# Splitting head 0's query projection, key scores and first top-k of the PEER stage into two halves across the tensor, scalar and vector engines

A Trainium2 kernel in raw Bass, reviewed for correctness before it was run.

## The reference

~~~python
import math
import jax, jax.numpy as jnp
from jax import lax
import numpy as np
D_MODEL = 2048
BATCH = 1
SEQ = 256
DEPTH = 1
CHUNK = 64
SB_HEADS = 8
SB_HEAD_DIM = 128
SB_WIDTH = SB_HEADS * SB_HEAD_DIM
SB_QBLOCK = 128
HG_HEADS = 8
HG_KEY_DIM = 128
HG_VAL_DIM = 128
HG_WIDTH = HG_HEADS * HG_KEY_DIM
HG_VWIDTH = HG_HEADS * HG_VAL_DIM
RMS_EPS = 1e-6
PEER_HEADS = 8
PEER_HALF = 128
PEER_QDIM = 2 * PEER_HALF
N_KEYS = 128
N_EXPERTS = N_KEYS * N_KEYS
PEER_TOPK = 16
PEER_TOKBLOCK = 128
DEEPNORM_ALPHA = (2.0 * DEPTH) ** 0.25
DEEPNORM_BETA = (8.0 * DEPTH) ** -0.25
LN_EPS = 1e-5
IN_SIZES = (SB_WIDTH, SB_WIDTH, SB_WIDTH,
            HG_WIDTH, HG_WIDTH, HG_VWIDTH, HG_VWIDTH,
            D_MODEL, D_MODEL)
IN_OFFSETS = tuple(int(v) for v in np.cumsum(IN_SIZES)[:-1])
D_IN = int(sum(IN_SIZES))
kernel_name = "hybrid_sb_hgrn2_peer_deepnorm_block"
def layer_norm(x, g, b):
    xf = x.astype(jnp.float32)
    mu = jnp.mean(xf, axis=-1, keepdims=True)
    var = jnp.mean(jnp.square(xf - mu), axis=-1, keepdims=True)
    y = (xf - mu) * lax.rsqrt(var + LN_EPS) * g.astype(jnp.float32) + b.astype(jnp.float32)
    return y.astype(x.dtype)
def split_heads(t, n_heads):
    bsz, seq, _ = t.shape
    return t.reshape(bsz, seq, n_heads, -1).transpose(0, 2, 1, 3)
def merge_heads(t):
    bsz, nh, seq, d = t.shape
    return t.transpose(0, 2, 1, 3).reshape(bsz, seq, nh * d)
def stick_breaking_attention(q, k, v):
    seq = q.shape[2]
    scale = 1.0 / math.sqrt(q.shape[-1])
    outs = []
    for blk in range(seq // SB_QBLOCK):
        start = blk * SB_QBLOCK
        end = start + SB_QBLOCK
        z = jnp.einsum('bhqd,bhkd->bhqk', q[:, :, start:end], k[:, :, :end]) * scale
        t_pos = start + jnp.arange(SB_QBLOCK)
        s_pos = jnp.arange(end)
        mask = s_pos[None, :] < t_pos[:, None]
        log_1mb = jnp.where(mask, jax.nn.log_sigmoid(-z), 0.0)
        tail = lax.cumsum(log_1mb, axis=3, reverse=True) - log_1mb
        w = jnp.where(mask, jnp.exp(jax.nn.log_sigmoid(z) + tail), 0.0)
        outs.append(jnp.einsum('bhqk,bhkd->bhqd', w, v[:, :, :end]))
    return jnp.concatenate(outs, axis=2)
def hgrn2_chunk_scan(q, k, log_f, v):
    bsz, nh, seq, dk = q.shape
    dv = v.shape[-1]
    nc = seq // CHUNK
    def to_chunks(t):
        return t.reshape(bsz, nh, nc, CHUNK, t.shape[-1]).transpose(2, 0, 1, 3, 4)
    causal = jnp.tril(jnp.ones((CHUNK, CHUNK), dtype=bool))
    def step(state, inp):
        qc, kc, lfc, vc = inp
        b = jnp.cumsum(lfc, axis=2)
        diff = b[:, :, :, None, :] - b[:, :, None, :, :]
        decay = jnp.exp(jnp.where(causal[:, :, None], diff, -jnp.inf))
        scores = jnp.einsum('bhtd,bhsd,bhtsd->bhts', qc, kc, decay)
        o = (jnp.einsum('bhts,bhse->bhte', scores, vc)
             + jnp.einsum('bhtd,bhde->bhte', qc * jnp.exp(b), state))
        b_last = b[:, :, -1:, :]
        new_state = (jnp.exp(b_last[:, :, 0, :])[..., None] * state
                     + jnp.einsum('bhsd,bhse->bhde', kc * jnp.exp(b_last - b), vc))
        return new_state, o
    init = jnp.zeros((bsz, nh, dk, dv), jnp.float32)
    _, o = lax.scan(step, init, (to_chunks(q), to_chunks(k), to_chunks(log_f), to_chunks(v)))
    return o.transpose(1, 2, 0, 3, 4).reshape(bsz, nh, seq, dv)
def hybrid_mixer(h, w_in, lower_bound, hg_norm_g, w_branch_a, w_branch_b, w_out):
    f32 = jnp.float32
    proj = h @ w_in
    sb_q, sb_k, sb_v, hg_q, hg_f, hg_i, hg_g, gate_a, gate_b = jnp.split(proj, IN_OFFSETS, axis=-1)
    a_out = stick_breaking_attention(split_heads(sb_q, SB_HEADS).astype(f32),
                                     split_heads(sb_k, SB_HEADS).astype(f32),
                                     split_heads(sb_v, SB_HEADS).astype(f32))
    a_out = merge_heads(a_out).astype(h.dtype)
    lb = lower_bound.astype(f32).reshape(HG_HEADS, 1, HG_KEY_DIM)
    fgate = lb + (1.0 - lb) * jax.nn.sigmoid(split_heads(hg_f, HG_HEADS).astype(f32))
    o = hgrn2_chunk_scan(split_heads(hg_q, HG_HEADS).astype(f32), 1.0 - fgate, jnp.log(fgate),
                         split_heads(hg_i, HG_HEADS).astype(f32))
    o = o * lax.rsqrt(jnp.mean(jnp.square(o), axis=-1, keepdims=True) + RMS_EPS)
    b_out = (merge_heads(o) * hg_norm_g.astype(f32)
             * jax.nn.silu(hg_g.astype(f32))).astype(h.dtype)
    merged = jax.nn.sigmoid(gate_a) * (a_out @ w_branch_a) + jax.nn.sigmoid(gate_b) * (b_out @ w_branch_b)
    return merged @ w_out
def peer_ffn(h, w_q, sub_keys, u_tab, v_tab):
    bsz, seq, d = h.shape
    n_tok = bsz * seq
    hf = h.reshape(n_tok, d)
    q = (hf @ w_q).reshape(n_tok, PEER_HEADS, 2, PEER_HALF).astype(jnp.float32)
    half_scores = jnp.einsum('thpd,hpnd->thpn', q, sub_keys.astype(jnp.float32))
    s_top, i_top = lax.top_k(half_scores, PEER_TOPK)
    cand = (s_top[:, :, 0, :, None] + s_top[:, :, 1, None, :]).reshape(n_tok, PEER_HEADS, -1)
    cand_idx = (i_top[:, :, 0, :, None] * N_KEYS + i_top[:, :, 1, None, :]).reshape(n_tok, PEER_HEADS, -1)
    best, pos = lax.top_k(cand, PEER_TOPK)
    expert_idx = jnp.take_along_axis(cand_idx, pos, axis=-1)
    gates = jax.nn.softmax(best, axis=-1).astype(h.dtype)
    n_blk = n_tok // PEER_TOKBLOCK
    def block(args):
        xb, ib, gb = args
        act = jnp.einsum('td,thkd->thk', xb, u_tab[ib])
        w = gb * jax.nn.gelu(act, approximate=False)
        return jnp.einsum('thk,thkd->td', w, v_tab[ib])
    out = lax.map(block, (hf.reshape(n_blk, PEER_TOKBLOCK, d),
                          expert_idx.reshape(n_blk, PEER_TOKBLOCK, PEER_HEADS, PEER_TOPK),
                          gates.reshape(n_blk, PEER_TOKBLOCK, PEER_HEADS, PEER_TOPK)))
    return out.reshape(bsz, seq, d)
def setup_inputs(seed: int = 0) -> dict:
    key = jax.random.key(seed)
    ks = jax.random.split(key, 20)
    def nrm(k, shape, scale):
        return jax.random.normal(k, shape, jnp.float32) * scale
    L = DEPTH
    return {
        "x": nrm(ks[0], (BATCH, SEQ, D_MODEL), 1.0),
        "c": nrm(ks[1], (BATCH, D_MODEL), 1.0),
        "w_ada": nrm(ks[2], (L, D_MODEL, 6 * D_MODEL), 0.5 * D_MODEL ** -0.5),
        "b_ada": nrm(ks[3], (L, 6 * D_MODEL), 0.01),
        "w_in": nrm(ks[4], (L, D_MODEL, D_IN), D_MODEL ** -0.5),
        "hg_lb_logits": nrm(ks[5], (DEPTH + 1, HG_WIDTH), 0.1),
        "hg_norm_g": 1.0 + nrm(ks[6], (L, HG_VWIDTH), 0.02),
        "w_branch_a": nrm(ks[7], (L, SB_WIDTH, D_MODEL), SB_WIDTH ** -0.5),
        "w_branch_b": nrm(ks[8], (L, HG_VWIDTH, D_MODEL), HG_VWIDTH ** -0.5),
        "w_out": nrm(ks[9], (L, D_MODEL, D_MODEL), DEEPNORM_BETA * D_MODEL ** -0.5),
        "ln1_g": 1.0 + nrm(ks[10], (L, D_MODEL), 0.02),
        "ln1_b": nrm(ks[11], (L, D_MODEL), 0.02),
        "peer_wq": nrm(ks[12], (L, D_MODEL, PEER_HEADS * PEER_QDIM), D_MODEL ** -0.5),
        "peer_subkeys": nrm(ks[13], (L, PEER_HEADS, 2, N_KEYS, PEER_HALF), PEER_HALF ** -0.5),
        "peer_u": nrm(ks[14], (L, N_EXPERTS, D_MODEL), D_MODEL ** -0.5),
        "peer_v": nrm(ks[15], (L, N_EXPERTS, D_MODEL), DEEPNORM_BETA),
        "ln2_g": 1.0 + nrm(ks[16], (L, D_MODEL), 0.02),
        "ln2_b": nrm(ks[17], (L, D_MODEL), 0.02),
    }
def reference(x, c, w_ada, b_ada, w_in, hg_lb_logits, hg_norm_g, w_branch_a, w_branch_b, w_out,
              ln1_g, ln1_b, peer_wq, peer_subkeys, peer_u, peer_v, ln2_g, ln2_b):
    lower_bounds = jnp.cumsum(jax.nn.softmax(hg_lb_logits.astype(jnp.float32), axis=0), axis=0)
    cond = jax.nn.silu(c)
    for layer in range(DEPTH):
        mod = cond @ w_ada[layer] + b_ada[layer]
        shift1, scale1, gate1, shift2, scale2, gate2 = [m[:, None, :] for m in jnp.split(mod, 6, axis=-1)]
        h = x * (1.0 + scale1) + shift1
        y = hybrid_mixer(h, w_in[layer], lower_bounds[layer], hg_norm_g[layer],
                         w_branch_a[layer], w_branch_b[layer], w_out[layer])
        x = layer_norm(DEEPNORM_ALPHA * x + (1.0 + gate1) * y, ln1_g[layer], ln1_b[layer])
        h = x * (1.0 + scale2) + shift2
        y = peer_ffn(h, peer_wq[layer], peer_subkeys[layer], peer_u[layer], peer_v[layer])
        x = layer_norm(DEEPNORM_ALPHA * x + (1.0 + gate2) * y, ln2_g[layer], ln2_b[layer])
    return x
_drawn_inputs = setup_inputs
def setup_inputs(seed=0):
    import zlib
    import numpy as np
    out = dict(_drawn_inputs(seed))
    spreads = {}
    factors = {'hg_norm_g': 3.181, 'ln2_g': 2.899, 'ln2_b': 2.826}
    for name, (base, spread) in spreads.items():
        noise = np.random.default_rng([zlib.crc32(name.encode()), seed]).standard_normal(out[name].shape)
        drawn = base * np.exp(spread * noise) if base else spread * noise
        out[name] = __import__('jax').numpy.asarray(drawn.astype(out[name].dtype))
    for name, factor in factors.items():
        out[name] = (out[name] * factor).astype(out[name].dtype)
    return out
~~~

## The kernel before

This version passed the check below.

Parts that the change does not touch are left out, as marked.

~~~python
import itertools
import math
from contextlib import ExitStack, contextmanager
import numpy as np
import concourse.bass as bass
from concourse import mybir
F32 = mybir.dt.float32
U32 = mybir.dt.uint32
ALU = mybir.AluOpType
ACT = mybir.ActivationFunctionType
AX_X = mybir.AxisListType.X
ds = bass.ds
P = 128
TOKENS = 256
BLOCKS = TOKENS // P
D_MODEL = 2048
KT = D_MODEL // P
HEADS = 8
HEAD_DIM = 128
COLS = 256
PAIRS = HEADS * HEAD_DIM // COLS
CHUNK = KT * COLS
BRANCH_KT = HEADS * HEAD_DIM // P
LEVELS = 7
ADA_COLS = 4096
TOPK = 16
SLOTS = HEADS * TOPK
N_KEYS = 128
U_RING, V_RING = 5, 5
DENSE = 32
FIRST_DENSE = N_KEYS - DENSE
GATHERED = FIRST_DENSE * N_KEYS
BATCH = 512 // DENSE
BATCHES = TOKENS // BATCH
MASKS = 8
QUADS = 4
GROUP = P // QUADS
QCOLS = D_MODEL // QUADS
ALPHA = 2.0 ** 0.25
LN_EPS = 1e-5
RMS_EPS = 1e-6
Z_SCALE = 1.0 / math.sqrt(HEAD_DIM)
LOWEST = -3.0e38
EARLY_PAIRS = 3
EARLY_TILES = EARLY_PAIRS * 2 * COLS // P
EARLY_STEPS = KT // 2
MOD_COLS = 4 * P
V_BANKS, V_SLOTS, V_TURNS = (7, 2, 2, 2), (0, 1, 2, 2), (0, 0, 0, 1)
# ... lines 49 to 51 left out
GATES = D_MODEL // COLS
OUT0 = GATE0 + 3 * GATES
QUERY0 = OUT0 + D_MODEL // COLS
N_CHUNKS = QUERY0 + D_MODEL // COLS
C_IDENT = 0
C_ONES = C_IDENT + P
C_LATER = C_ONES + P
C_BEFORE = C_LATER + P
C_LEVELS = C_BEFORE + 3 * P
C_IOTA = C_LEVELS + 8 * P
C_SAME = C_IOTA + N_KEYS
C_MEAN = C_SAME + GROUP
C_END = C_MEAN + P
# ... lines 65 to 104 left out
def block_kernel(nc, consts, x_rows, x_t, cond_cols, ada_early, ada_late, bias_cols, bias_late, w_early, weights, lb_logits, norm_gain,
                 ln_rows, subkeys_t, expert_u, expert_v, dense_u, x_mid, out):
    with ExitStack() as ctx:
        def sb(name, shape, dt=F32):
            return ctx.enter_context(nc.sbuf_tensor(name, shape, dt))
        def sem(name):
            return ctx.enter_context(nc.semaphore(name))
# ... lines 112 to 179 left out
        WORK = 5088
# ... lines 181 to 201 left out
        at[0] = 0
        sk = part(2048).rearrange("p (c n) -> p c n", c=2 * HEADS)
        pq_t = [part(512) for _ in range(2)]
        out_term = pq_t[0].rearrange("p (b n) -> p b n", b=BLOCKS)
        rest = part(256).rearrange("p (c n) -> p c n", c=2)
        cand = part(256).rearrange("p (a c) -> p a c", a=TOPK)
# ... lines 208 to 216 left out
        expert = sb("expert", [P, BLOCKS, SLOTS], U32)
        late = pq_t[0][:, 0:256].rearrange("p (c n) -> p c n", c=2)
        act = [part(TOPK) for _ in range(2)]
        gel_q, wgt_q = part(TOPK), part(TOPK)
        gates_left = part(BLOCKS * SLOTS).rearrange("p (b s) -> p b s", b=BLOCKS)
        gates_q = part(BLOCKS * SLOTS).rearrange("p (b s) -> p b s", b=BLOCKS)
        col_t = part(TOKENS)
        distance = [pq_t[1][:, n * N_KEYS:(n + 1) * N_KEYS] for n in range(2)]
        raw_act = [pq_t[0][:, n * TOKENS:(n + 1) * TOKENS] for n in range(2)]
        products = [xr[:, 1], sk.rearrange("p c n -> p (c n)")]
        expert_q = sb("expert_q", [P, BLOCKS, SLOTS], U32)
        ps = ctx.enter_context(nc.psum_tensor("ps", [P, 8, 512], F32))
# ... lines 229 to 233 left out
        ada_used = [sem1(f"ada{s}_used") for s in range(2)]
        dve_step, act_step = sem("vector_steps"), sem("scalar_steps")
        early_loaded = [sem(f"early{s}_loaded") for s in range(2)]
        early_used = [sem1(f"early{s}_used") for s in range(2)]
        s_ones, s_first_mod = sem("ones_ready"), sem("first_products_summed")
        s_cleared, s_zero, s_sig, s_cond = sem("sums_cleared"), sem("mod_rows_cleared"), sem("cond_exp"), sem("cond_ready")
        s_mod, s_modc, s_h = sem("mod_products"), sem("mod_cols_ready"), sem("h_ready")
        s_q, s_k, s_v, s_z, s_log = sem("q_ready"), sem("k_ready"), sem("v_ready"), sem("scores"), sem("log_ready")
        s_pen, s_tail, s_u, s_wexp, s_w = sem("penalty"), sem("tails"), sem("w_log"), sem("w_exp"), sem("w_ready")
        s_pv, s_at = sem("attn_products"), sem1("attn_ready")
        s_ef, s_f, s_lf, s_d, s_x2 = sem("f_exp"), sem("f_ready"), sem("f_log_ready"), sem("decay_logs"), sem("decay_exp")
        s_hq, s_hv, s_eg, s_g, s_x3 = sem("hq_ready"), sem("hv_ready"), sem("g_exp"), sem1("g_ready"), sem("factors")
        s_lv, s_lvr, s_sc = sem("level_products"), sem("levels_read"), sem1("hgrn_scores")
        s_cr, s_crr, s_o, s_rs = sem("cross_products"), sem("cross_ready"), sem("o_products"), sem("rstd_ready")
        s_on, s_tr, s_bt = sem("o_normed"), sem("o_transposed"), sem1("hgrn_ready")
        s_ea, s_eb, s_a, s_am, s_bm = sem1("ga_exp"), sem1("gb_exp"), sem("branch_a"), sem1("a_merged"), sem1("b_merged")
        s_mm, s_row, s_mg = sem("mod_row_products"), sem1("mod_rows_ready"), sem1("merged_ready")
        s_xr, s_ln, s_sk = sem("x_rows_loaded"), [sem("ln1_loaded"), sem("ln2_loaded")], sem("subkeys_loaded")
        s_cen = sem("rows_read")
        s_x1, s_mid, s_xq = sem("x_mid_ready"), sem("x_mid_stored"), sem("x_quads_loaded")
        s_mean, s_avg, s_dev, s_spread = sem("quad_means"), sem("row_means"), sem("quad_variances"), sem("row_variances")
        s_y, s_var, s_std, s_xn, s_fin = sem1("out_added"), sem("ln_var"), sem("ln_rstd"), sem("x_normed"), sem("rows_final")
        s_h2, s_h2p, s_h2t = sem("h2_ready"), sem("h2_transposed"), sem("h2t_ready")
        s_pq, s_ks, s_kept = sem("pq_ready"), sem("key_scores"), sem("scores_kept")
        s_sd, s_se, s_ex, s_gt = sem("soft_in"), sem("soft_exp"), sem("experts_ready"), sem("gates_ready")
        s_exq, s_gq, s_gl = sem("experts_in_quads"), sem("gates_in_quads"), sem("gathered_gates_ready")
        dense_loaded = [sem(f"dense{s}_loaded") for s in range(2)]
        dense_used = [sem1(f"dense{s}_used") for s in range(2)]
        s_dact, s_tok, s_slot = sem("dense_act_ready"), sem("choice_transposed"), sem("choice_by_slot")
        s_col, s_colv, s_rowm, s_gmm, s_dw = sem("col_masks_act"), sem("col_masks_dve"), sem("row_masks"), sem("gate_products"), sem("dense_weights")
        s_dv, s_raw = sem("dense_v_added"), sem1("raw_act_used")
        u_loaded = [sem(f"u{s}_loaded") for s in range(U_RING)]
        u_used = [sem1(f"u{s}_used") for s in range(U_RING)]
        v_loaded = [sem(f"v{s}_loaded") for s in range(V_RING)]
        v_used = [sem1(f"v{s}_used") for s in range(V_RING)]
        s_gel, s_wgt, s_out = sem("gelu_ready"), sem("spread_weights_ready"), sem("out_stored")
        block = ctx.enter_context(nc.Block())
        halves = [slice(0, D_MODEL // 2), slice(D_MODEL // 2, D_MODEL)]
        def wait_alone(engine, sem, value):
            engine.wait_ge(sem, value)
            engine.nop(nofuse=True)
        def wait_for_row(engine, row):
            engine.wait_ge(u_used[row % U_RING], 2 + row // U_RING)
        F_ATTN = (4, 4, 4, 4)
        F_HGRN = tuple(n + m * 2 for n, m in zip(F_ATTN, (1, 1, 1, 0)))
        F_GATE = tuple(n + PAIRS for n in F_HGRN)
        F_OUT = tuple(n + m * GATES for n, m in zip(F_GATE, (1, 1, 1, 0)))
        F_QUERY = tuple(n + 2 for n in F_OUT)
        F_END = tuple(n + m * 4 for n, m in zip(F_QUERY, (1, 1, 0, 0)))
        FIRST_MASKS = 5
        FIRST_BESIDE = 8
# ... lines 285 to 289 left out
        def shares(steps, count):
            return {step: range(i * count // len(steps), (i + 1) * count // len(steps)) for i, step in enumerate(steps)}
        BEFORE_MASKS = 20
        DENSE_U_AT = shares(dense_steps[0], 4 * BEFORE_MASKS)
        for step, pieces in shares(dense_steps[1], 4 * (DENSE - BEFORE_MASKS)).items():
            DENSE_U_AT[step] = [4 * BEFORE_MASKS + i for i in pieces]
        DENSE_V_AT = shares(v_steps, 4 * DENSE)
        TOKENS_AT = shares(mask_steps, TOKENS)
        SOFT_AT = {choice_steps[4 * k - 2]: k for k in range(3, BLOCKS * HEADS)}
        BATCHES_OF_HEADS = [(0, 0, 1), (0, 1, 4), (0, 4, HEADS), (1, 0, HEADS)]
        QUADS_AT = {choice_steps[11]: ("experts", 1), choice_steps[14]: ("gates", 1), choice_steps[27]: ("experts", 2),
                    choice_steps[30]: ("gates", 2), (5, 1): ("experts", 3), (5, 2): ("gates", 3)}
        ACT_DELAY, MIX_DELAY = 2, 6
        GELU_AT, MIXED_AT, DONE_TOKENS = {}, {}, {}
# ... lines 304 to 308 left out
        WEIGH_AT, DONE_TILES = {}, {}
        for step in row_order[:row_order.index((HEADS, TOPK - 1)) + 1]:
            if step in mask_steps and mask_steps.index(step) >= MIX_DELAY and mask_steps.index(step) % 4 == MIX_DELAY % 4:
                WEIGH_AT[step] = mixed
                DONE_TILES[mixed] = done
# ... lines 314 to 321 left out
        def _(sp):
# ... lines 323 to 350 left out
            sp.wait_ge(s_mg, 1 + GATES)
            sp.dma_start(sk, subkeys_t).then_inc(s_sk, 16)
            stream(4, QUERY0, range(2), F_QUERY)
            for s in range(2):
# ... lines 355 to 358 left out
            for a in range(DENSE, 2 * DENSE):
                sp.wait_ge(dense_used[a % 2], 1 + a // 2)
                sp.dma_start(dense_slot[a % 2], expert_v[GATHERED + (a - DENSE) * P:GATHERED + (a - DENSE + 1) * P, :])\
                    .then_inc(dense_loaded[a % 2], 16)
            sp.wait_ge(s_mid, 16 * BLOCKS)
            for j in range(QUADS):
                sp.dma_start(xq[j * GROUP:(j + 1) * GROUP].rearrange("t b g c -> t (b g) c"),
                             x_mid.rearrange("(a t) (j c) -> j t a c", t=GROUP, j=QUADS)[j]).then_inc(s_xq, 16)
            sp.wait_ge(s_gmm, TOKENS)
            for j in range(QUADS):
                sp.dma_start(ln2q[j * GROUP:(j + 1) * GROUP], ln_rows[2:4, j * QCOLS:(j + 1) * QCOLS].partition_broadcast(GROUP))\
# ... lines 370 to 377 left out
        def _(pool):
# ... lines 379 to 394 left out
            pool.dma_start(ln1, ln_rows[0:2, :].partition_broadcast(P)).then_inc(s_ln[0], 16)
            def gather_row(table, indices, n, e, slots, row_used, row_loaded):
                row = n * TOPK + e
                ring = len(slots)
                wait_alone(pool, row_used[row % ring], 1 + row // ring)
                column = n % HEADS * TOPK + e
                pool.indirect_dma_start(slots[row % ring], None, table,
                                        bass.IndirectOffsetOnAxis(ap=indices[:, n // HEADS, column:column + 1], axis=0),
                                        bounds_check=GATHERED - 1, oob_is_err=False)\
                    .then_inc(row_loaded[row % ring], 16)
            def gather_u(n, e):
                gather_row(expert_u, expert, n, e, u_slot, u_used, u_loaded)
            def gather_v(n, e):
                gather_row(expert_v, expert_q, n, e, v_slot, v_used, v_loaded)
            for b in range(BLOCKS):
                pool.wait_ge(s_x1, b + 1)
                pool.dma_start(x_mid[b * P:(b + 1) * P, :], xr[:, b]).then_inc(s_mid, 16)
            wait_alone(pool, s_ex, 1)
            for e in range(TOPK):
# ... lines 414 to 432 left out
        def _(act_e):
# ... lines 434 to 449 left out
            def q_copy(pair, bank):
                run(qk_t[:, pair, 0], ps[:, bank, :].rearrange("p (h t) -> p h t", h=2), ACT.Copy, scale=Z_SCALE).then_inc(s_q, 1)
            def v_copy(pair):
                act_e.wait_ge(used[V_SLOTS[pair]], 1 + F_ATTN[V_SLOTS[pair]] + V_TURNS[pair] + 1)
                run(v_rows, ps[:, V_BANKS[pair], :].rearrange("p (b n) -> p b n", b=2), ACT.Copy).then_inc(s_v, 1)
            act_e.wait_ge(s_first_mod, 1)
            for pair in (0, 2, 1):
                q_copy(pair, 2 * pair)
            v_copy(0)
            for pair in range(PAIRS):
# ... lines 460 to 465 left out
                act_e.wait_ge(s_pv, pair + 1)
                run(attn_t[:, 2 * pair:2 * pair + 2, :], ps[:, 7, :].rearrange("p (h t) -> p h t", h=2), ACT.Copy).then_inc(s_at, 1)
                if pair == EARLY_PAIRS - 1:
                    act_e.wait_ge(used[0], 1 + F_ATTN[0] + 2)
# ... lines 470 to 472 left out
            with me.loop(PAIRS, 5) as i:
# ... lines 474 to 478 left out
                act_e.wait_ge(used[1], i + (1 + F_HGRN[1] + 1))
                run(hq_t, ps[:, 1, :], ACT.Copy).then_inc(s_hq, 1)
                act_e.wait_ge(s_d, i + 1)
                run(decay[:, 0:4], decay[:, 0:4], ACT.Exp).then_inc(s_x2, 1)
                run(decay[:, 4:8], decay[:, 4:8], ACT.Exp).then_inc(s_x2, 1)
                act_e.wait_ge(used[2], i + (1 + F_HGRN[2] + 1))
                run(hv_rows, ps[:, 2, :].rearrange("p (b n) -> p b n", b=2), ACT.Copy).then_inc(s_hv, 1)
                act_e.wait_ge(s_cr, i + 1)
                run(cross_t, ps[:, 2, 0:256].rearrange("p (h t) -> p h t", h=2), ACT.Copy).then_inc(s_crr, 1)
                act_e.wait_ge(s_o, i + 1)
                for m in range(4):
# ... lines 490 to 503 left out
            for n in range(12):
                act_e.wait_ge(s_mm, n + 1)
                run(mod_rows[:, n * 512:(n + 1) * 512], ps[:, 5 + n % 2, :], ACT.Copy).then_inc(s_row, 1)
            act_e.wait_ge(s_mm, 13)
            run(gate2q, ps[:, 5, :], ACT.Identity, bias=1.0).then_inc(s_row, 1)
# ... lines 509 to 529 left out
            def gelu(n):
# ... lines 531 to 533 left out
                to_quads(lambda k, g: gel_q[k * GROUP:(k + 1) * GROUP, g * QUADS:(g + 1) * QUADS],
                         lambda k, g: act[n % 2][g * GROUP:(g + 1) * GROUP, k * QUADS:(k + 1) * QUADS], ACT.Gelu).then_inc(s_gel, 1)
            def to_quads(target, source, function):
                for k in range(QUADS):
                    for g in range(QUADS):
                        last = run(target(k, g), source(k, g), function)
                        if k * QUADS + g < QUADS * QUADS - 1:
                            me.step(last)
                return last
            def batch_to_quads(target, source, i):
                b, first, end = BATCHES_OF_HEADS[i]
                grouped = target[:, b, :].rearrange("p (h g q) -> p h g q", h=HEADS, g=QUADS)
                by_slot = source[:, b, :].rearrange("p (h k q) -> p h k q", h=HEADS, k=QUADS)
                return to_quads(lambda k, g: grouped[k * GROUP:(k + 1) * GROUP, first:end, g, :],
                                lambda k, g: by_slot[g * GROUP:(g + 1) * GROUP, first:end, k, :], ACT.Copy)
            def experts_to_quads(i):
                b, _, end = BATCHES_OF_HEADS[i]
# ... lines 551 to 560 left out
            def dense_gelu(a):
                done = DONE_TOKENS[a]
                act_e.wait_ge(dense_used[a % 2], 2 + a // 2)
                if a == 16:
                    act_e.wait_ge(s_ex, HEADS)
                    wait_for_row(act_e, 3 * TOPK - 1)
                if done < TOKENS:
                    last = run(dense_act[a // 16][:, a % 16, done:TOKENS], ps[:, 4 + a % 2, done:TOKENS], ACT.Gelu)
                if done:
                    if done < TOKENS:
                        me.step(last)
                    earlier = sum(DONE_TOKENS[x] > 0 for x in range(a - 1))
                    act_e.wait_ge(s_raw, 1 + earlier)
                    last = run(raw_act[a % 2][:, 0:done], ps[:, 4 + a % 2, 0:done], ACT.Gelu)
                last.then_inc(s_dact, 1)
            def choice_by_slot(b):
                t = slice(b * P, (b + 1) * P)
                act_e.wait_ge(s_tok, b + 1)
                run(row_t[:, t], ps[:, 6, 0:P], ACT.Copy)
                run(col_t[:, t], ps[:, 6, P:2 * P], ACT.Copy)
                run(minus_col_t[:, t], ps[:, 6, P:2 * P], ACT.Copy, scale=-1.0)
                run(gate_t[:, t], ps[:, 6, 2 * P:3 * P], ACT.Copy)
                run(minus_gate_t[:, t], ps[:, 6, 2 * P:3 * P], ACT.Copy, scale=-1.0).then_inc(s_slot, 1)
            def mask_cols(t):
                if t >= MASKS:
                    act_e.wait_ge(s_gmm, t - MASKS + 1)
                act_e.wait_ge(s_slot, t // P + 1)
                me.link(run(distance[t // 2 % 2], keys, ACT.Abs, bias=minus_col_t[:, t:t + 1]))
                run(col_mask[:, t % MASKS], distance[t // 2 % 2], ACT.Relu, bias=gate_t[:, t:t + 1], scale=minus_gate_t[:, t:t + 1])\
                    .then_inc(s_col, 1)
            for h in range(HEADS):
                s = h % 2
                act_e.wait_ge(used[s], 1 + F_QUERY[s] + h // 2 + 1)
                run(pq_t[s], ps[:, 6 + s, :], ACT.Copy).then_inc(s_pq, 1)
                act_e.wait_ge(s_ks, h + 1)
                if h == 0:
                    act_e.wait_ge(s_mid, 16 * BLOCKS)
                for b in range(BLOCKS):
                    last = run(kept_scores[b][:, 2 * h:2 * h + 2, :],
                               ps[:, 4 + b, s * 2 * N_KEYS:(s + 1) * 2 * N_KEYS].rearrange("p (c n) -> p c n", c=2), ACT.Copy)
                last.then_inc(s_kept, 1)
                if h == 0:
                    soft_exp(0)
                if h == 1:
                    experts_to_quads(0)
                if h == 4:
                    soft_exp(1)
                    gates_to_quads(0)
                    gelu(0)
                if h == 6:
                    soft_exp(2)
            for n in range(1, BLOCKS * HEADS):
                for e in range(TOPK):
                    if (n, e) in SOFT_AT:
                        nc.scalar.preload_act_table_set("natural_log_exp_and_others")
                        soft_exp(SOFT_AT[n, e])
                        nc.scalar.preload_act_table_set("gelu_and_others")
                    if (n, e) in QUADS_AT:
                        of, i = QUADS_AT[n, e]
                        (experts_to_quads if of == "experts" else gates_to_quads)(i)
                    if n == FIRST_MASKS and e == 0:
                        for b in range(BLOCKS):
                            choice_by_slot(b)
                    for a in GELU_AT.get((n, e), ()):
                        dense_gelu(a)
                    for t in TOKENS_AT.get((n, e), ()):
                        if t % 2 == 0:
                            mask_cols(t)
                    if n == BLOCKS * HEADS - 1 and e == 6:
                        nc.scalar.preload_act_table_set("natural_log_exp_and_others")
                        rstd_of_groups(0, 0, QUADS)
# ... lines 632 to 636 left out
        LEVEL_BANKS = (3, 5, 0, 3)
        @block.tensor
        def _(pe):
            mm = nc.tensor.matmul
            def project_t(bank, slot, rhs, tiles=KT, first=0, halves=range(2)):
                for c in halves:
                    for k in range(tiles):
                        last = mm(ps[:, bank, c * TOKENS:(c + 1) * TOKENS], ring[slot][:, first + k, c * P:(c + 1) * P],
                                  rhs[:, k, :], start=(k == 0), stop=(k == tiles - 1))
                return last
            def project_rows(bank, slot, lhs, blocks=range(BLOCKS)):
                for b in blocks:
                    for k in range(KT):
                        last = mm(ps[:, bank, b * COLS:(b + 1) * COLS], lhs[:, k, b * P:(b + 1) * P],
                                  ring[slot][:, k, :], start=(k == 0), stop=(k == KT - 1))
                return last
            pe.wait_ge(s_ones, 1)
            for g in range(EARLY_STEPS):
                pe.wait_ge(used[(2 * g + 1) % 4], 2 + (2 * g + 1) // 4)
                for j in range(4):
                    last = mm(ps[:, 6 + g % 2, j:j + 1], mod_sum[g % 2][:, j * P:(j + 1) * P], one_col, start=True, stop=True)
                last.then_inc(s_mod, 1)
                pe.wait_ge(early_loaded[g % 2], (g // 2 + 1) * 16)
# ... lines 660 to 712 left out
            tails(2)
            project_t(0, 0, h_t, halves=[1]).then_inc(used[0], 1)
            attend(2)
            pe.wait_ge(loaded[1], (F_ATTN[1] + 2) * 16)
# ... lines 717 to 727 left out
            with pe.Fori(0, PAIRS) as i:
# ... lines 729 to 761 left out
                last.then_inc(s_o, 1)
                project_t(7, 3, h_t, halves=[1]).then_inc(used[3], 1)
                pe.wait_ge(s_on, i + 1)
                for m in range(4):
# ... lines 766 to 780 left out
            def spread_mod_rows(which):
                for n in which:
                    if n > 1:
                        pe.wait_ge(s_row, n)
                    if n == 12:
# ... lines 786 to 789 left out
                        continue
                    mm(ps[:, 5 + n % 2, :], ones, mod_rows[:, n * 512:(n + 1) * 512], start=True, stop=True).then_inc(s_mm, 1)
            for s in range(2):
                pe.wait_ge(ada_used[s], 1 + KT)
# ... lines 794 to 813 left out
            def weigh_row(n, e):
# ... lines 815 to 817 left out
                for j in range(QUADS):
                    last = mm(ps[j * GROUP:(j + 1) * GROUP, n // HEADS * QUADS + g, :], spread_w[n % 2][:, e, :],
                              v_slot[row % V_RING][:, j * QCOLS:(j + 1) * QCOLS],
                              start=n % HEADS == 0 and e % QUADS == 0, stop=False, skip_group_check=True)
                last.then_inc(v_used[row % V_RING], 1)
            def mean_of_quads(turn, groups, column, source, ready, done):
                pe.wait_ge(ready, turn + 1)
                for a in groups:
                    last = mm(ps[:, a, column:column + 1], mean_quads, source[:, a:a + 1], start=True, stop=True, skip_group_check=True)
                last.then_inc(done, 1)
            def means(turn, groups):
# ... lines 829 to 831 left out
            def dense_u_piece(i):
# ... lines 833 to 838 left out
                for k in range(4 * q, 4 * q + 4):
                    last = mm(ps[:, 4 + a % 2, 0:TOKENS], tile[:, k, :], h2_t[:, k, :], start=k == 0, stop=k == KT - 1)
                if q == 3:
                    last.then_inc(dense_used[a % 2], 1)
            def dense_v_piece(i):
# ... lines 844 to 847 left out
                for r in range(2 * q, 2 * q + 2):
                    for j in range(QUADS):
                        last = mm(ps[j * GROUP:(j + 1) * GROUP, r, :], dense_act[a // 16][:, a % 16, r * GROUP:(r + 1) * GROUP],
                                  dense_slot[t % 2][:, j * QCOLS:(j + 1) * QCOLS], start=False, stop=False, skip_group_check=True)
                if i == 4 * DENSE - 1:
                    last.then_inc(s_dv, 1)
                elif q == 3:
                    last.then_inc(dense_used[t % 2], 1)
            def transpose_choice(b):
                if b:
                    pe.wait_ge(s_slot, b)
                for c in range(2):
                    nc.tensor.transpose(ps[:, 6, c * P:(c + 1) * P], halves_of[:, c, b, :], ident)
                nc.tensor.transpose(ps[:, 6, 2 * P:3 * P], gates[:, b, :], ident).then_inc(s_tok, 1)
            def spread_gates(t):
                i = t // BATCH
                if t % BATCH == 0:
                    pe.wait_ge(s_rowm, i + 1)
                    if i > 1:
                        pe.wait_ge(s_dw, i - 1)
                if t % 2 == 0:
                    pe.wait_ge(s_col, t // 2 + 1)
                else:
                    pe.wait_ge(s_colv, t // 2 + 1)
                mm(ps[:, 6 + i % 2, t % BATCH * DENSE:(t % BATCH + 1) * DENSE], col_mask[:, t % MASKS], row_mask[i % 2][:, t % BATCH, :],
                   start=True, stop=True, skip_group_check=True).then_inc(s_gmm, 1)
            for h in range(HEADS):
                s = h % 2
                pe.wait_ge(loaded[s], (F_QUERY[s] + h // 2 + 1) * 16)
                for i in range(4):
                    for k in range(8 * (i % 2), 8 * (i % 2) + 8):
                        last = mm(ps[:, 6 + s, i // 2 * TOKENS:(i // 2 + 1) * TOKENS], ring[s][:, k, i // 2 * P:(i // 2 + 1) * P],
                                  h2_t[:, k, :], start=k == 0, stop=k == KT - 1)
                    if i == 3:
                        last.then_inc(used[s], 1)
                    if h == HEADS - 2 and i == 0:
                        pe.wait_ge(s_wgt, 1)
                    if h >= HEADS - 2:
                        weigh_row(0, 4 * (h - HEADS + 2) + i)
                pe.wait_ge(s_pq, h + 1)
                if h > 1:
                    pe.wait_ge(s_kept, h - 1)
                for b in range(BLOCKS):
                    for c in range(2):
                        last = mm(ps[:, 4 + b, (2 * s + c) * N_KEYS:(2 * s + c + 1) * N_KEYS],
                                  pq_t[s][:, c * TOKENS + b * P:c * TOKENS + (b + 1) * P], sk[:, 2 * h + c, :], start=True, stop=True)
                last.then_inc(s_ks, 1)
            pe.wait_ge(s_kept, HEADS)
            for n in range(1, BLOCKS * HEADS + 1):
                pe.wait_ge(s_wgt, n)
                if n == FIRST_MASKS:
                    pe.wait_ge(s_gt, BLOCKS * HEADS)
                    for b in range(BLOCKS):
                        transpose_choice(b)
                    pe.wait_ge(s_slot, BLOCKS)
                if n == HEADS + 1:
                    pe.wait_ge(s_dw, BATCHES)
                for e in range(FIRST_BESIDE if n == 1 else 0, TOPK):
                    weigh_row(n - 1, e)
                    for i in DENSE_U_AT.get((n, e), ()):
                        dense_u_piece(i)
                    for t in TOKENS_AT.get((n, e), ()):
                        spread_gates(t)
                    for i in DENSE_V_AT.get((n, e), ()):
                        dense_v_piece(i)
                    if n == BLOCKS * HEADS - 2 and e == 13:
                        means(0, range(QUADS))
                    if n == BLOCKS * HEADS - 1 and e == 4:
                        variances(0, range(QUADS))
                    if n == BLOCKS * HEADS and e >= QUADS and e % QUADS == 1:
                        means(e // QUADS, [QUADS + e // QUADS - 1])
                    if n == BLOCKS * HEADS and e >= QUADS and e % QUADS == 3:
                        variances(e // QUADS, [QUADS + e // QUADS - 1])
            means(QUADS, [BLOCKS * QUADS - 1])
            variances(QUADS, [BLOCKS * QUADS - 1])
        @block.vector
        def _(dve):
# ... lines 925 to 928 left out
            dve.wait_ge(s_cols, 64)
            me.link(v.tensor_tensor(lb_max, logits[:, 0], logits[:, 1], ALU.max))
            me.step(v.tensor_tensor(logits[:, 0], logits[:, 0], lb_max, ALU.subtract))
            v.tensor_tensor(logits[:, 1], logits[:, 1], lb_max, ALU.subtract).then_inc(s_cond, 1)
# ... lines 933 to 942 left out
            for g in range(EARLY_STEPS):
# ... lines 944 to 946 left out
                for a in range(2):
# ... lines 948 to 951 left out
                    for r in range(KT // 2):
                        factor = cond[:, a * KT // 2 + r:a * KT // 2 + r + 1]
                        if a == 0 and r == 0:
                            row = v.tensor_scalar(total, tile[:, r], factor, None, ALU.mult)
                        else:
# ... lines 957 to 1089 left out
            for i in range(2):
                for s in range(4):
                    dve.wait_ge(used[s], i + (1 + F_OUT[s] + 1))
                    dve.wait_ge(s_y, i * 4 + (1 + s))
                    c = slice((i * 4 + s) * COLS, (i * 4 + s + 1) * COLS)
                    for b in range(BLOCKS):
                        last = v.scalar_tensor_tensor(out=y[:, b], in0=gate1[:, c], scalar=1.0, in1=ps[:, s, b * COLS:(b + 1) * COLS],
# ... lines 1097 to 1126 left out
                dve.wait_ge(s_xn, b + 1)
                me.link(v.tensor_tensor(xr[:, b], xr[:, b], ln1[:, 0], ALU.mult))
                v.tensor_tensor(xr[:, b], xr[:, b], ln1[:, 1], ALU.add).then_inc(s_x1, 1)
            def spread(a, n):
                return a.unsqueeze(2).to_broadcast([P, n, TOPK])
            def best8(values, source):
                for value, scores in zip(values, source):
                    me.step(v.max(value[:, 0:8], scores))
                wait_alone(dve, *me.reached())
            def strike(values, indices, source, reduced):
                for j in range(len(source)):
                    me.step(v.max_index(indices[j][:, 0:8], values[j][:, 0:8], source[j]))
                    me.step(v.match_replace(reduced[j], values[j][:, 0:8], source[j], LOWEST))
                wait_alone(dve, *me.reached())
            def next8(values, indices, reduced):
                for value, left in zip(values, reduced):
                    me.step(v.max(value[:, 8:16], left))
                wait_alone(dve, *me.reached())
                for j in range(len(reduced)):
                    me.step(v.max_index(indices[j][:, 8:16], values[j][:, 8:16], reduced[j]))
                me.settle()
            def choice(k):
                b, h = k // HEADS, k % HEADS
                own = slice(h * TOPK, (h + 1) * TOPK)
                wait_alone(dve, s_kept, h + 1)
                values, indices = [top_v[:, c] for c in range(2)], [top_i[:, c] for c in range(2)]
                source, left = [kept_scores[b][:, 2 * h + c, :] for c in range(2)], [rest[:, c] for c in range(2)]
                best8(values, source)
                strike(values, indices, source, left)
                next8(values, indices, left)
                yield
                me.step(v.tensor_copy(top_if, top_i[:]))
                me.step(v.tensor_tensor(cand, spread(top_v[:, 0], TOPK), top_v[:, 1].unsqueeze(1).to_broadcast([P, TOPK, TOPK]), ALU.add))
                wait_alone(dve, *me.reached())
                pairs, pairs_left = [cand.rearrange("p a c -> p (a c)")], [onehot[:, 0:256]]
                best8([best], pairs)
                strike([best], [pos[:]], pairs, pairs_left)
                yield
                next8([best], [pos[:]], pairs_left)
                v.tensor_scalar(gates[:, b, own], best, best[:, 0:1], None, ALU.subtract).then_inc(s_sd, 1)
                me.step(v.tensor_scalar(hilo[:, 0], pos[:], 4, None, ALU.logical_shift_right))
                me.link(v.tensor_scalar(hilo[:, 1], pos[:], 15, None, ALU.bitwise_and))
                me.link(v.tensor_copy(hilo_f, hilo[:].rearrange("p c k -> p (c k)")))
                me.link(v.tensor_tensor(onehot.rearrange("p (k a) -> p k a", a=TOPK), spread(hilo_f, 2 * TOPK),
                                        iota.unsqueeze(1).to_broadcast([P, 2 * TOPK, TOPK]), ALU.is_equal))
                yield
                for c in range(2):
                    half = onehot[:, c * 256:(c + 1) * 256].rearrange("p (k a) -> p k a", a=TOPK)
                    me.step(v.tensor_tensor(half, half, top_if[:, c].unsqueeze(1).to_broadcast([P, TOPK, TOPK]), ALU.mult))
                me.settle()
                me.link(v.tensor_reduce(halves_of[:, :, b, own], onehot.rearrange("p (c k a) -> p c k a", c=2, a=TOPK), AX_X, ALU.add))
                me.link(v.scalar_tensor_tensor(out=expert_f[:, 0:TOPK], in0=halves_of[:, 0, b, own], scalar=float(N_KEYS),
                                               in1=halves_of[:, 1, b, own], op0=ALU.mult, op1=ALU.add))
                v.tensor_copy(expert[:, b, own], expert_f[:, 0:TOPK]).then_inc(s_ex, 1)
            def normed_gates(k):
                b, h = k // HEADS, k % HEADS
                own = slice(h * TOPK, (h + 1) * TOPK)
                dve.wait_ge(s_se, k + 1)
                me.link(v.tensor_reduce(soft_sum, gates[:, b, own], AX_X, ALU.add))
# ... lines 1186 to 1190 left out
            def reduce_row(n, e):
                row = n * TOPK + e
                s = row % U_RING
                if n == 3 and e == 0:
                    dve.wait_ge(s_kept, HEADS)
                if row:
                    dve.wait_ge(u_used[(row - 1) % U_RING], 2 + (row - 1) // U_RING)
# ... lines 1198 to 1200 left out
            def weigh(n):
                b, h = n // HEADS, n % HEADS
                dve.wait_ge(s_gel, n + 1)
                dve.wait_ge(s_gq, 1 + next(i for i, (c, first, end) in enumerate(BATCHES_OF_HEADS) if c == b and first <= h < end))
                me.link(v.tensor_tensor(wgt_q, gel_q, gates_q[:, b, h * TOPK:(h + 1) * TOPK], ALU.mult))
                if n > 1:
# ... lines 1207 to 1293 left out
            for _ in range(4):
                next(picks)
            dve.wait_ge(s_mid, 16 * BLOCKS)
            block0 = block0_rows()
            for n in range(BLOCKS * HEADS):
# ... lines 1299 to 1330 left out
def kernel(x, c, w_ada, b_ada, w_in, hg_lb_logits, hg_norm_g, w_branch_a, w_branch_b, w_out,
# ... lines 1332 to 1373 left out
    args = [nc.dram_tensor(n, a.shape, F32, kind="ExternalInput").ap() for n, a in arrays.items()]
    out = nc.dram_tensor("out", (TOKENS, D_MODEL), F32, kind="ExternalOutput").ap()
    x_mid = nc.dram_tensor("x_mid", (TOKENS, D_MODEL), F32, kind="Internal").ap()
# ... lines 1377 to 1380 left out
~~~

## The change

The change shortens the start of the PEER stage. For head 0, the first half of the query is handed to the scalar engine as soon as its sixteen matmuls are done, scored against the first sub-key table while the second half is still being projected, and kept. The vector engine can then begin the first top-k of choice 0 on that half instead of waiting for both. The second query half goes to bank 7, so that the scalar engine can read bank 6 meanwhile, and four new semaphores carry the hand-overs. Heads 1 to 7 keep their old schedule.

~~~diff
--- before.py
+++ after.py
@@ -254,8 +254,9 @@
         s_mean, s_avg, s_dev, s_spread = sem("quad_means"), sem("row_means"), sem("quad_variances"), sem("row_variances")
         s_y, s_var, s_std, s_xn, s_fin = sem1("out_added"), sem("ln_var"), sem("ln_rstd"), sem("x_normed"), sem("rows_final")
         s_h2, s_h2p, s_h2t = sem("h2_ready"), sem("h2_transposed"), sem("h2t_ready")
         s_pq, s_ks, s_kept = sem("pq_ready"), sem("key_scores"), sem("scores_kept")
+        s_half, s_pq_half, s_ks_half, s_first = sem("query_half"), sem("pq_half_ready"), sem("key_scores_half"), sem("first_scores_kept")
         s_sd, s_se, s_ex, s_gt = sem("soft_in"), sem("soft_exp"), sem("experts_ready"), sem("gates_ready")
         s_exq, s_gq, s_gl = sem("experts_in_quads"), sem("gates_in_quads"), sem("gathered_gates_ready")
         dense_loaded = [sem(f"dense{s}_loaded") for s in range(2)]
         dense_used = [sem1(f"dense{s}_used") for s in range(2)]
@@ -587,19 +588,35 @@
                 act_e.wait_ge(s_slot, t // P + 1)
                 me.link(run(distance[t // 2 % 2], keys, ACT.Abs, bias=minus_col_t[:, t:t + 1]))
                 run(col_mask[:, t % MASKS], distance[t // 2 % 2], ACT.Relu, bias=gate_t[:, t:t + 1], scale=minus_gate_t[:, t:t + 1])\
                     .then_inc(s_col, 1)
+            def keep(h, b, halves):
+                s = h % 2
+                return run(kept_scores[b][:, 2 * h + halves.start:2 * h + halves.stop, :],
+                           ps[:, 4 + b, (2 * s + halves.start) * N_KEYS:(2 * s + halves.stop) * N_KEYS].rearrange("p (c n) -> p c n", n=N_KEYS),
+                           ACT.Copy)
+            def first_scores():
+                act_e.wait_ge(s_half, 1)
+                run(pq_t[0][:, 0:TOKENS], ps[:, 6, 0:TOKENS], ACT.Copy).then_inc(s_pq_half, 1)
+                act_e.wait_ge(s_ks_half, 1)
+                act_e.wait_ge(s_mid, 16 * BLOCKS)
+                me.step(keep(0, 1, slice(0, 1)))
+                keep(0, 0, slice(0, 1)).then_inc(s_first, 1)
+                act_e.wait_ge(used[0], 1 + F_QUERY[0] + 1)
+                run(pq_t[0][:, TOKENS:2 * TOKENS], ps[:, 7, TOKENS:2 * TOKENS], ACT.Copy).then_inc(s_pq, 1)
+                act_e.wait_ge(s_ks, 1)
+                keep(0, 0, slice(1, 2)).then_inc(s_first, 1)
+                keep(0, 1, slice(1, 2)).then_inc(s_kept, 1)
+            first_scores()
             for h in range(HEADS):
                 s = h % 2
-                act_e.wait_ge(used[s], 1 + F_QUERY[s] + h // 2 + 1)
-                run(pq_t[s], ps[:, 6 + s, :], ACT.Copy).then_inc(s_pq, 1)
-                act_e.wait_ge(s_ks, h + 1)
-                if h == 0:
-                    act_e.wait_ge(s_mid, 16 * BLOCKS)
-                for b in range(BLOCKS):
-                    last = run(kept_scores[b][:, 2 * h:2 * h + 2, :],
-                               ps[:, 4 + b, s * 2 * N_KEYS:(s + 1) * 2 * N_KEYS].rearrange("p (c n) -> p c n", c=2), ACT.Copy)
-                last.then_inc(s_kept, 1)
+                if h:
+                    act_e.wait_ge(used[s], 1 + F_QUERY[s] + h // 2 + 1)
+                    run(pq_t[s], ps[:, 6 + s, :], ACT.Copy).then_inc(s_pq, 1)
+                    act_e.wait_ge(s_ks, h + 1)
+                    for b in range(BLOCKS):
+                        last = keep(h, b, slice(0, 2))
+                    last.then_inc(s_kept, 1)
                 if h == 0:
                     soft_exp(0)
                 if h == 1:
                     experts_to_quads(0)
@@ -870,28 +887,37 @@
                 else:
                     pe.wait_ge(s_colv, t // 2 + 1)
                 mm(ps[:, 6 + i % 2, t % BATCH * DENSE:(t % BATCH + 1) * DENSE], col_mask[:, t % MASKS], row_mask[i % 2][:, t % BATCH, :],
                    start=True, stop=True, skip_group_check=True).then_inc(s_gmm, 1)
+            def score_half(h, c):
+                s = h % 2
+                for b in range(BLOCKS):
+                    last = mm(ps[:, 4 + b, (2 * s + c) * N_KEYS:(2 * s + c + 1) * N_KEYS],
+                              pq_t[s][:, c * TOKENS + b * P:c * TOKENS + (b + 1) * P], sk[:, 2 * h + c, :], start=True, stop=True)
+                return last
             for h in range(HEADS):
                 s = h % 2
                 pe.wait_ge(loaded[s], (F_QUERY[s] + h // 2 + 1) * 16)
                 for i in range(4):
                     for k in range(8 * (i % 2), 8 * (i % 2) + 8):
-                        last = mm(ps[:, 6 + s, i // 2 * TOKENS:(i // 2 + 1) * TOKENS], ring[s][:, k, i // 2 * P:(i // 2 + 1) * P],
+                        last = mm(ps[:, 6 + max(s, i // 2 if h == 0 else 0), i // 2 * TOKENS:(i // 2 + 1) * TOKENS], ring[s][:, k, i // 2 * P:(i // 2 + 1) * P],
                                   h2_t[:, k, :], start=k == 0, stop=k == KT - 1)
                     if i == 3:
                         last.then_inc(used[s], 1)
+                    if h == 0 and i == 1:
+                        last.then_inc(s_half, 1)
+                    if h == 0 and i == 2:
+                        pe.wait_ge(s_pq_half, 1)
+                        score_half(h, 0).then_inc(s_ks_half, 1)
                     if h == HEADS - 2 and i == 0:
                         pe.wait_ge(s_wgt, 1)
                     if h >= HEADS - 2:
                         weigh_row(0, 4 * (h - HEADS + 2) + i)
                 pe.wait_ge(s_pq, h + 1)
                 if h > 1:
                     pe.wait_ge(s_kept, h - 1)
-                for b in range(BLOCKS):
-                    for c in range(2):
-                        last = mm(ps[:, 4 + b, (2 * s + c) * N_KEYS:(2 * s + c + 1) * N_KEYS],
-                                  pq_t[s][:, c * TOKENS + b * P:c * TOKENS + (b + 1) * P], sk[:, 2 * h + c, :], start=True, stop=True)
+                for c in range(1 if h == 0 else 0, 2):
+                    last = score_half(h, c)
                 last.then_inc(s_ks, 1)
             pe.wait_ge(s_kept, HEADS)
             for n in range(1, BLOCKS * HEADS + 1):
                 pe.wait_ge(s_wgt, n)
@@ -1147,14 +1173,15 @@
                 me.settle()
             def choice(k):
                 b, h = k // HEADS, k % HEADS
                 own = slice(h * TOPK, (h + 1) * TOPK)
-                wait_alone(dve, s_kept, h + 1)
                 values, indices = [top_v[:, c] for c in range(2)], [top_i[:, c] for c in range(2)]
                 source, left = [kept_scores[b][:, 2 * h + c, :] for c in range(2)], [rest[:, c] for c in range(2)]
-                best8(values, source)
-                strike(values, indices, source, left)
-                next8(values, indices, left)
+                for own_halves in ((slice(0, 1), slice(1, 2)) if k == 0 else (slice(0, 2),)):
+                    wait_alone(dve, *((s_first, own_halves.stop) if k == 0 else (s_kept, h + 1)))
+                    best8(values[own_halves], source[own_halves])
+                    strike(values[own_halves], indices[own_halves], source[own_halves], left[own_halves])
+                    next8(values[own_halves], indices[own_halves], left[own_halves])
                 yield
                 me.step(v.tensor_copy(top_if, top_i[:]))
                 me.step(v.tensor_tensor(cand, spread(top_v[:, 0], TOPK), top_v[:, 1].unsqueeze(1).to_broadcast([P, TOPK, TOPK]), ALU.add))
                 wait_alone(dve, *me.reached())
~~~

## The check

The check is the build for the chip, then a run in the instruction-level simulator with its race detector on. The run must end, and the outputs must be finite and agree with the reference within bounds. The ways it can end:

A. it passes
B. a data race: two accesses to the same memory (SBUF, PSUM or DRAM) that nothing orders, a PSUM bank conflict among them
C. a semaphore race: a wait that different increments can meet, or an increment or clear that is not ordered with a wait and can change what the wait sees
D. deadlock or hang: instructions wait on each other for ever, whether the build finds the cycle, the simulator stops, or the run times out
E. NaN or inf turns up in an output or on the way
F. wrong values: finite, but they differ from the reference by more than the check allows
G. a read of memory that was never written or still holds another tile's data, or an access out of bounds
H. the build refuses the kernel: no space, an operand or instruction that the hardware rules do not allow, or a check of the builder such as low-precision accumulation
I. the chip stops the program with an error

## The review, before the run

**Bank 6 and bank 7, head 0.** `6 + max(s, i // 2 if h == 0 else 0)` gives banks 6, 6, 7, 7 for `i` = 0 to 3.
- The scalar engine reads bank 6 columns 0:256 after `s_half`, which sits on the last matmul of `i == 1`. The tensor engine then writes only bank 7, 4 or 5 until head 2.
- Bank 7 columns 256:512 are read after `used[0]`, which sits on the last matmul of `i == 3`.
- Head 1 overwrites bank 7 only after `pe.wait_ge(s_pq, h + 1)` at the end of head 0. That increment is on the bank 7 copy itself.

**Bank 7 is now written one head sooner.** The old first write came after `s_pq` reached 1. An earlier reader of bank 7 could only be older work or the copies that build `h2_t`. The loop has no `h2_t` wait, and `i` = 0 and 1 already read all 16 k-tiles for both token blocks. All those copies must therefore be awaited before the loop. The wait itself is in lines not shown.

**Banks 4 and 5.** `score_half(0, 0)` writes columns 0:128 of both, and the scalar engine reads them after `s_ks_half`. `score_half(0, 1)` writes columns 128:256 of the same banks, which would be a collision if the reads were still running. It waits for `s_pq` >= 1, and that increment follows both first-half `keep` calls in the scalar queue. The Trainium skill's PSUM page calls that queue strict FIFO and lets a semaphore on an engine instruction stand for completion. The old code relied on the same order for `kept_scores[0]`. Head 1 writes these banks after `s_pq` >= 2, which follows all of `first_scores`.

**Accumulation.** The bank 7 group stays open across `score_half(0, 0)`, which starts and stops groups only in banks 4 and 5. A start clears bits of its own bank only, so the sum in bank 7 survives. For heads 1 to 7 the loop is now c outside and b inside, with the same closed matmuls.

**Semaphore counts.**
- `s_half`, `s_pq_half` and `s_ks_half` each get one increment and are awaited at 1.
- `s_first` gets two, both from the scalar engine on block 0, and is awaited at 1 and 2.
- `s_pq`, `s_ks` and `s_kept` still get one increment per head, so every `h + 1` and `h - 1` wait holds.
- The visible list plus four stays below the 256 on the core, of which some are reserved.

**Deadlock.** The chain is tensor `i == 1`, scalar copy, tensor scores after `i == 2`, scalar keeps, tensor `i == 3`, scalar copy, tensor second scores. `i == 3` has no wait of its own. `s_mid` depends only on `s_x1` and the Pool stores.

**SBUF.**
- `pq_t[0]` is written in disjoint halves. Head 2 rewrites it after `s_ks` >= 1.
- `s_mid` is still awaited before the first write into `kept_scores`.
- The vector engine reads `kept_scores[0][:, 0]` while column group 1 is written, and those bytes are disjoint.
- Choice 8 reads block 1 after `s_kept`, which follows both block 1 writes.
- Choice 0 can now finish, and `s_ex` rise, before `keep(0, 1, slice(1, 2))` ends. Nothing released by `s_ex` needs that half; its reader waits on `s_kept`.

**Vector code.** `values`, `indices`, `source` and `left` are lists, so slicing them by `own_halves` works, and `next8` ends in `me.settle()`. The first half writes only its own columns of `top_v`, `top_i` and `rest`.

**Shapes and numerics.** `keep` yields [P, 1, 128] or [P, 2, 128] on both sides. The parameter `halves` shadows the outer list only locally. The arithmetic is unchanged.

Least trust: the earlier write of bank 7, and the reuse of banks 4 and 5 between the halves, which is ordered only through the later `s_pq` copy.

A 0.87, B 0.05, C 0.01, D 0.02, E 0.01, F 0.01, G 0.01, H 0.02, I 0.00
Forecast: A

## The result

The version passed the check.

## An earlier try

An earlier version of this change failed with a data race:

~~~text
PsumBankConflict: PSUM bank conflict (core 0): Activation READ(ps) and the earlier PE WRITE(ps) both use PSUM bank 6, partitions 0-31, and nothing orders them: the earlier instruction is PE instruction #2248 and engine Activation is only synchronized with PE instructions through #2240. Two engines may not access one 2048-byte PSUM bank within the same 32-partition quadrant at the same time, reads included and whether or not their bytes overlap (here partitions 0-127 on PE and 0-127 on Activation): the bank is one single-ported RAM per partition and the hardware does not arbitrate. On trn2 the NEFF runs to completion and NRT reports TRAINIUM_NC_ERROR_TYPE_PSUM_COLLISION (NRT_EXEC_COMPLETED_WITH_ERR, code 1004), a colliding read can return corrupted data and a colliding Activation or DVE write is mostly dropped; measured for every pairing of a PE write, an Activation read or write and a DVE read or write in one block, clean across quadrants and across banks. Order the two with a semaphore wait, or put them on different banks. (neuron-cc's scheduler fences such pairs, in a pass concourse does not run; Tile serializes the accesses to each PSUM bank.)
[cut]
~~~

From that version to this one:

~~~diff
--- before.py
+++ after.py
@@ -596,19 +596,19 @@
                            ACT.Copy)
             def first_scores():
                 act_e.wait_ge(s_half, 1)
                 run(pq_t[0][:, 0:TOKENS], ps[:, 6, 0:TOKENS], ACT.Copy).then_inc(s_pq_half, 1)
                 act_e.wait_ge(s_ks_half, 1)
                 act_e.wait_ge(s_mid, 16 * BLOCKS)
                 me.step(keep(0, 1, slice(0, 1)))
                 keep(0, 0, slice(0, 1)).then_inc(s_first, 1)
                 act_e.wait_ge(used[0], 1 + F_QUERY[0] + 1)
-                run(pq_t[0][:, TOKENS:2 * TOKENS], ps[:, 6, TOKENS:2 * TOKENS], ACT.Copy).then_inc(s_pq, 1)
+                run(pq_t[0][:, TOKENS:2 * TOKENS], ps[:, 7, TOKENS:2 * TOKENS], ACT.Copy).then_inc(s_pq, 1)
                 act_e.wait_ge(s_ks, 1)
                 keep(0, 0, slice(1, 2)).then_inc(s_first, 1)
                 keep(0, 1, slice(1, 2)).then_inc(s_kept, 1)
             first_scores()
             for h in range(HEADS):
                 s = h % 2
                 if h:
                     act_e.wait_ge(used[s], 1 + F_QUERY[s] + h // 2 + 1)
                     run(pq_t[s], ps[:, 6 + s, :], ACT.Copy).then_inc(s_pq, 1)
@@ -893,19 +893,19 @@
                 for b in range(BLOCKS):
                     last = mm(ps[:, 4 + b, (2 * s + c) * N_KEYS:(2 * s + c + 1) * N_KEYS],
                               pq_t[s][:, c * TOKENS + b * P:c * TOKENS + (b + 1) * P], sk[:, 2 * h + c, :], start=True, stop=True)
                 return last
             for h in range(HEADS):
                 s = h % 2
                 pe.wait_ge(loaded[s], (F_QUERY[s] + h // 2 + 1) * 16)
                 for i in range(4):
                     for k in range(8 * (i % 2), 8 * (i % 2) + 8):
-                        last = mm(ps[:, 6 + s, i // 2 * TOKENS:(i // 2 + 1) * TOKENS], ring[s][:, k, i // 2 * P:(i // 2 + 1) * P],
+                        last = mm(ps[:, 6 + max(s, i // 2 if h == 0 else 0), i // 2 * TOKENS:(i // 2 + 1) * TOKENS], ring[s][:, k, i // 2 * P:(i // 2 + 1) * P],
                                   h2_t[:, k, :], start=k == 0, stop=k == KT - 1)
                     if i == 3:
                         last.then_inc(used[s], 1)
                     if h == 0 and i == 1:
                         last.then_inc(s_half, 1)
                     if h == 0 and i == 2:
                         pe.wait_ge(s_pq_half, 1)
                         score_half(h, 0).then_inc(s_ks_half, 1)
                     if h == HEADS - 2 and i == 0:
~~~

## Which parts matter

Each of these was run through the same check:

- the change without its part at lines 591 to 601 (from `for h in range(HEADS):`) of the kernel before: deadlocked ("DeadlockException: Deadlock detected! / simulate(): machine quiescent with 41 timeline(s) still parked — deadlock: /   core 0 I-10521: parked on SemWait { wait: SyncWait { sync_type: semaphore, id: 197, ant_name: Some("first_scores_kept"), wait_mode: sem_ge_imm, wait_value: Some(1), wait_reg: None }, receive_overhead_ns: 11 }")
- the change without its part at lines 890 to 1156 (from `for b in range(BLOCKS):`) of the kernel before: passed the check

## Why

**Bank 6 decides it.** The earlier try kept both query halves of head 0 in bank 6. The scalar copy behind `act_e.wait_ge(s_half, 1)` read columns 0:256 with nothing ordering it against the tensor engine's writes of columns 256:512 in `i == 2`.

`s_half` sits on the last matmul of `i == 1`. The eight matmuls of `i == 2` come next in code order, and only after them stands `pe.wait_ge(s_pq_half, 1)`. Those eight are therefore the only bank 6 writes of head 0 that nothing orders against that copy. `i == 3` lies behind the wait, and the second copy waits on `used[0]`. The tool reported this pair on bank 6 and says that disjoint bytes do not help.

The two changed lines remove the pair. `6 + max(s, i // 2 if h == 0 else 0)` gives banks 6, 6, 7, 7, and the second copy reads `ps[:, 7, TOKENS:2 * TOKENS]`. Both had to move together. Moving only the write would leave the copy reading old bytes of bank 6 (not run).

**Bank 7.** The copy waits on `used[0]`, carried by the last matmul of `i == 3`. Head 1 overwrites the bank after `pe.wait_ge(s_pq, h + 1)` of head 0, and that increment is on the copy. Between `i == 2` and `i == 3` the partial sum is open. `score_half(h, 0)` starts groups only in banks 4 and 5, so it clears no bits of bank 7.

**Banks 4 and 5.** The scalar engine reads columns 0:128 after `s_ks_half`. The second-half scores go into the same banks after `s_pq` reaches 1, and that copy follows both first-half `keep` calls in the scalar queue. An `s_pq` increment posted before those calls would recreate the reported kind of conflict (not run).

The version without its part from line 890 also passed. There the end of head 0 scores both halves again, behind the same `s_pq` wait, and choice 0 waits on `s_kept` as before. So neither skipping the repeated scores nor the early `s_first` wait is needed for correctness. What they can change is the timing, and none is shown.

**Semaphores and progress.** The new semaphores tie three engines together. Without the scalar part the run deadlocked, with the wait on `first_scores_kept` at 1 among the parked ones. In that version nothing increments `s_first` or `s_pq_half`.

By code order the tensor engine then stops at `pe.wait_ge(s_pq_half, 1)` after `i == 2`. The old scalar code stands at its `used[0]` wait, which `i == 3` would have raised. The vector engine stands at `s_first`. The printed text names only the last of these waits.

In the full version each increment comes before its wait in a chain with no cycle. `s_pq`, `s_ks` and `s_kept` keep one increment per head.

**Kept scores.** `act_e.wait_ge(s_mid, 16 * BLOCKS)` still stands before the first `keep`. `s_kept` for head 0 is on the last of the four calls, so choice 8 cannot read block 1 early.

**Not settled.** Banks 7, 4 and 5, and the first half of `pq_t[0]`, are all first written sooner than before. For earlier scalar readers of banks 4 and 5, `s_pq_half` closes this by queue order. The waits that order any other older users cannot all be traced in the printed lines; the pass shows that they suffice in the simulator, but not which they are.

## On a chip

The simulator's race detector found no unordered PSUM pair. On a chip, as the Trainium skill's PSUM page states, such a pair, when its accesses overlap, raises a hardware error and can give wrong data, so the pass rests on the semaphores ordering there as they are modelled. Nothing shown is a chip run, and nothing shown measures whether the split saves time.

## The review in hindsight

The forecast was right. The deciding step was the bank count "banks 6, 6, 7, 7 for `i` = 0 to 3", followed by the remark that the tensor engine writes only banks 7, 4 or 5 until head 2. That is exactly the place where the earlier try failed. The step on banks 4 and 5, that `s_pq` follows both first-half `keep` calls, agrees with both passing versions.

There is a real gap. Among the PSUM banks, the review asked about older readers for bank 7 only. Banks 4 and 5 are also first written sooner, after `i == 2` instead of after `i == 3`, and the first half of `pq_t[0]` is written sooner too, although the printed code aliases that buffer as `out_term`, `late` and `raw_act[0]`. The `s_pq_half` wait covers earlier scalar readers of the banks, but the review did not say so. It cost nothing here.

## What to carry to other kernels

When a hand-over is moved into the middle of a PSUM fill, list every write the producer still issues between the signal and its next wait on the reader. If any of them falls in the bank and 32-partition quadrant being read, the pair can conflict even at disjoint columns; move the later half to another bank, and move its write and its read together. Then check each bank and buffer that is now written earlier against its older users. For each new wait, check that the part that raises its semaphore is there too: with the scalar part missing here, nothing raised `s_pq_half` or `s_first`, and the run deadlocked, while leaving out the vector engine's wait on `s_first` passed.
